# A change to a kernel

A Trainium2 kernel in raw Bass. Each change is traced through the code before it is run; then its result is given, and at the end why.

## The inputs

From the reference program:

~~~python
D_MODEL = 1024
BATCH = 1
SEQ = 256
DEPTH = 2
GRID_W = 64
CTX_LEN = 256
N_MIXERS = 3
EPS = 1e-6
ROPE_BASE = 10000.0
Q_BLOCK = 128
N_MOD = 6
MLA_HEADS = 8
MLA_NOPE = 128
MLA_ROPE = 64
MLA_V = 128
MLA_Q_RANK = 384
MLA_KV_RANK = 256
HG_HEADS = 8
HG_DK = D_MODEL // HG_HEADS
HG_DV = D_MODEL // HG_HEADS
HG_CHUNK = 64
DF_HEADS = 8
DF_DQK = D_MODEL // (2 * DF_HEADS)
DF_DV = 2 * DF_DQK
D_FF = -(-(8 * D_MODEL) // (3 * 256)) * 256
N_MLA = (DEPTH + N_MIXERS - 1) // N_MIXERS
N_HG = (DEPTH + N_MIXERS - 2) // N_MIXERS
N_DF = DEPTH // N_MIXERS
A_HEADS = 8
A_KV_HEADS = 2
A_GROUP = A_HEADS // A_KV_HEADS
A_HEAD_DIM = 64
A_WIDTH = A_HEADS * A_HEAD_DIM
A_KV_WIDTH = A_KV_HEADS * A_HEAD_DIM
A_SCALE = A_HEAD_DIM ** -0.5
ROPE_THETA = 10000.0
ROPE_FREQS = A_HEAD_DIM // 4
B_GROUPS = 4
B_WIDTH = D_MODEL // 2
B_GROUP_DIM = B_WIDTH // B_GROUPS
POOL_WINDOWS = (2, 4, 8, 16)
EVEN_IN = A_WIDTH + 2 * A_KV_WIDTH + B_WIDTH
EVEN_OUT = A_WIDTH + B_WIDTH
C_HEADS = 16
def setup_inputs(seed=0):
    out = dict(first_inputs(seed))
    for name, value in second_inputs(seed + 1).items():
        if name != "x":
            out[name + "_2"] = value
    return out
def setup_inputs(seed=0):
    import zlib
    import numpy as np
    out = dict(_drawn_inputs(seed))
    spreads = {}
    factors = {'norm1_w': 4.713,
     'norm2_w': 5.658,
     'mla_q_norm_w': 8.0,
     'mla_kv_norm_w': 8.0,
     'mla_qn_w': 8.0,
     'mla_qr_w': 8.0,
     'mla_kn_w': 8.0,
     'mla_kr_w': 8.0,
     'hg_o_norm_w': 25.567,
     'a_q_gain_2': 64.0,
     'a_k_gain_2': 63.711,
     'na_rel_bias_2': 27.593,
     'moe_b_group_2': 64.0,
     'moe_b_expert_2': 58.384,
     'ctx_2': 4.573,
     'c_ctx_2': 5.497,
     'ada_b_2': 8.0,
     'norm_mix_g_2': 6.349,
     'norm_ffn_g_2': 8.0,
     'pool_w_2': 4.028,
     'pool_scale_2': 8.0,
     'odd_w_in_2': 3.927,
     'odd_w_out_2': 3.906,
     'moe_w_group_2': 6.681,
     'moe_w_expert_2': 6.608,
     'moe_w1_2': 6.276,
     'moe_w3_2': 5.834,
     'moe_w2_2': 5.814}
    for name, (base, spread) in spreads.items():
        noise = np.random.default_rng([zlib.crc32(name.encode()), seed]).standard_normal(out[name].shape)
        drawn = base * np.exp(spread * noise) if base else spread * noise
        out[name] = jnp.asarray(drawn.astype(out[name].dtype))
    for name, factor in factors.items():
        out[name] = (out[name] * factor).astype(out[name].dtype)
    return out
~~~

## The kernel

This version passes the check below. Parts that the changes do not touch are left out, as marked.

~~~python
import math
from collections import namedtuple
import numpy as np
import concourse.bass as bass
from concourse import mybir
F32 = mybir.dt.float32
I32 = mybir.dt.int32
ALU = mybir.AluOpType
ACT = mybir.ActivationFunctionType
AX = mybir.AxisListType
P = 128
D = 1024
KD = D // P
S = 256
T = 2 * S
NT = T // P
# ... lines 17 to 20 left out
QR, KVR, ROPE = 384, 256, 64
MLA_IN = QR + KVR + ROPE
HD = 64
# ... lines 24 to 28 left out
NR = NG + NE
# ... lines 30 to 38 left out
FIRST = 8
# ... lines 40 to 48 left out
    at, out = 0, {}
# ... lines 50 to 54 left out
CON, NCON = places(CONSTS)
# ... lines 56 to 113 left out
        self.sem = nc.alloc_semaphore(name)
        self.base = base
    def at(self, n):
        return n + self.base
    def passed(self, n):
        self.base += n
class Chain:
    def __init__(self, eng, signal, turn=0, each=0):
        self.eng, self.counts, self.turn, self.each, self.n = eng, signal, turn, each, 0
    def __call__(self, ins):
        self.n += 1
        ins.then_inc(self.counts.sem, 1)
        self.eng.wait_ge(self.counts.sem, self.counts.at(self.turn * self.each + self.n))
def build(nc, io, out):
    act_, dve_, pe_ = nc.scalar, nc.vector, nc.tensor
# ... lines 129 to 131 left out
    A = sb("A", [P, KD, T])
    RING = sb("RING", [P, SLOTS, SLOT])
    BIG = sb("BIG", [P, FB * T])
    WORK = sb("WORK", [P, KD * T])
# ... lines 136 to 138 left out
    MODS = sb("MODS", [P, 4, 48, 2])
    GAIN = sb("GAIN", [P, 2, KD])
    CST = sb("CST", [P, CON["decay"][0]])
    SPARE = sb("SPARE", [P, 2, SLOT])
    V = sb("V", [P, NVEC])
    CS = sb("CS", [P, 2, KD, 32])
    SMALL = sb("SMALL", [P, 640])
# ... lines 146 to 149 left out
    PB = nc.alloc_psum_tensor("PB", [P, 8, T], F32)
    def con(name):
        return CST[:, CON[name][0]:CON[name][1]]
    def vec(name, a=0, b=None):
        x, y = VEC[name]
        return V[:, x + a:(y if b is None else x + b)]
    IDENT, ONES, PAIR, TURN, TRI = (con(n) for n in ("ident", "ones", "pair", "turn", "tri"))
    signals = {}
    def sig(name):
        if name not in signals:
            signals[name] = Signal(nc, name)
        return signals[name]
    loaded = [sig(f"loaded{s}") for s in range(SPOTS)]
    used = [sig(f"used{s}") for s in range(SPOTS)]
    for name in ("inputs_in", "stored", "dve_step", "act_step", "squared", "summed", "rooted", "normed",
                 "silu_made", "h_made", "drained", "projected", "scored", "peaked", "exped", "shared", "flipped",
                 "turned", "weighted", "carried", "staged", "gated", "forgot", "logged", "summed_up", "decayed",
                 "spread", "levelled", "levels_ready", "kx_flipped", "kx_copied", "state_made", "state_copied",
# ... lines 168 to 171 left out
                 "cleared", "mod_flipped", "inverted", "second_in", "cvec_in", "consts_in", "x_in", "late_in",
                 "silued", "chunk_made", "gained", "row_made", "row_squared", "row_rooted", "row_normed",
                 "row_flipped", "row_copied", "unit_made", "value_copied", "unit_squared", "unit_summed",
                 "unit_rooted", "unit_normed", "unit_flipped", "unit_copied", "mod_added", "bounded", "q_made",
                 "queried", "valued", "scanned", "level_exped", "read_in", "masked", "cross_made", "cross_copied",
                 "row_kept", "row_summed", "gains_in", "wide_in", "wide_silued", "dotted", "product_made", "piled",
                 "chunk_in0", "chunk_in1", "chunk_in2", "chunk_in3", "xg_copied", "h_flipped", "h_copied",
                 "y_copied", "weighed"):
        sig(name)
    def tile(s, k, n, at=0):
        return RING[:, s, at:at + k * n].rearrange("p (k n) -> p k n", k=k)
    def passed(**counts):
        for name, n in counts.items():
# ... lines 185 to 195 stand in the diff
        x = VEC["ada_b"][0] + 48 * layer
        return V[:, bass.ds(at + x, n)].unsqueeze(2).broadcast_to([P, n, 2])
    def chunk_products(bank, layer, a, w):
        for k in range(4):
            last = pe_.matmul(PB[32 * k:32 * k + 32, bank, :], CS[:, layer // 2, 4 * a + k, :], w[:, k * T:(k + 1) * T],
                              start=a == 0, stop=a == 1)
        return last
    def chunk_flips(bank, at, row):
        for m in range(4):
# ... lines 205 to 211 stand in the diff
            return MORE[:, (n - 5) * SLOT:(n - 4) * SLOT] if n < 7 else RING[:, 5, :]
# ... lines 213 to 235 stand in the diff
                        pe.wait_ge(sig("squared").sem, sig("squared").at(k // 2 + 1))
                    else:
                        pe.wait_ge(sig("staged").sem, sig("staged").at(k // 2 + 1))
# ... lines 239 to 254 stand in the diff
                act.wait_ge(sig("cvec_in").sem, sig("cvec_in").at(16))
                act_.activation(CS[:], CS[:], ACT.Silu).then_inc(sig("silued").sem, 1)
                act.wait_ge(sig("x_in").sem, sig("x_in").at(32))
# ... lines 258 to 274 stand in the diff
                    dve_.tensor_tensor(WORK[:, k * T:(k + 1) * T], X[:, k, :], X[:, k, :], ALU.mult) \
                        .then_inc(sig("staged").sem, 1)
                dve.wait_ge(sig("rooted").sem, sig("rooted").at(1))
                chain(dve_.reciprocal(ROOT[:, 0, :], ROOT[:, 0, :]))
# ... lines 279 to 300 stand in the diff
    def act_roots(act, items, n):
        act.wait_ge(sig("summed").sem, sig("summed").at(n + 1))
        for j, (src, _, _, total, _, width, r) in enumerate(items):
            w = src[0].shape[-1]
            last = act_.activation(ROOT[0:r, j, 0:w], total, ACT.Sqrt, bias=con("eps")[0:r], scale=1.0 / width)
        last.then_inc(sig("rooted").sem, 1)
    def first_rows(sp, w, before):
        sp.wait_ge(used[0].sem, used[0].at(before))
        sp.dma_start(RING[:, 0, :], w[0]).then_inc(loaded[0].sem, 16)
    def side_shares(sides):
        spots = [(j, x) for j in range(len(sides)) for x in range(2)]
        return spots[:len(sides)], spots[len(sides):]
    def side_dots(dve, of, sides, share, i, chunk):
        dots = 8 * len(sides)
        for j, x in share:
# ... lines 316 to 328 left out
            dve.sem_inc(used[s].sem, 1)
            if x == 1:
                dve_.tensor_tensor(MODS[:, side, bass.ds(4 * chunk, 4), :],
                                   DOTS[:, j, :].rearrange("p (n w) -> p n w", w=2),
                                   ada_bias(side, 4 * chunk, 4), ALU.add).then_inc(sig("mod_added").sem, 1)
    def boundary(product, gain, layer, shift, scale, t, free, rest, sides=(), begun=False):
        at = {name: signal.base for name, signal in signals.items()}
        def of(name, n):
            return signals[name].sem, at[name] + n
# ... lines 338 to 403 left out
        def act_part(act):
# ... lines 405 to 410 left out
            act_.activation(ROOT[:, 0, 0:t], PB[:, 0, 0:t], ACT.Sqrt, bias=con("eps"), scale=1.0 / D) \
                .then_inc(sig("rooted").sem, 1)
            for k in range(KD):
                act.wait_ge(*of("spread", k + 1))
                for w in range(streams):
                    last = act_.activation(A[:, k, half(w)], A[:, k, half(w)], ACT.Identity, bias=piece(layer, shift, k, w))
                last.then_inc(sig("normed").sem, 1)
        def dve_part(dve):
# ... lines 419 to 424 left out
            last.then_inc(sig("gained").sem, 1)
# ... lines 426 to 438 left out
            dve.wait_ge(*of("gained", 1))
            dve.wait_ge(*of("rooted", 1))
            dve_.reciprocal(ROOT[:, 0, 0:t], ROOT[:, 0, 0:t]).then_inc(sig("inverted").sem, 1)
            dve.wait_ge(*of("inverted", 1))
            for k in range(KD):
# ... lines 444 to 446 left out
                last.then_inc(sig("spread").sem, 1)
        def ready(pe, k):
            pe.wait_ge(*of("normed", k + 1))
        def multiplied(eng):
            if product:
                eng.wait_ge(*of("product_made", KD))
# ... lines 453 to 468 left out
    def side_tile(sp, s, side, i, a):
        sp.dma_start(RING[:, s, :], ada_of(side)[i, a]).then_inc(loaded[s].sem, 16)
# ... lines 471 to 476 left out
    def feed_rest(w13, sides, context=False):
        def rest(sp):
            for s in range(2):
                sp.dma_start(RING[:, s, :], w13[s]).then_inc(loaded[s].sem, 16)
            for c in sorted({side // 2 for side in sides}):
                sp.dma_start(WIDE[:, c].rearrange("p w k -> p (w k)"), io["cwide"][c]).then_inc(sig("wide_in").sem, 16)
# ... lines 483 to 486 left out
    def feed_forward(join, w13, w2, layer, t, context=False, sides=()):
# ... lines 488 to 491 left out
        def of(name, n):
            return signals[name].sem, signals[name].at(n)
        with nc.Block() as block:
            @block.sync
            def _(sp):
                def side_loads(share, i):
                    for j, x in share:
                        s = 2 + 2 * j + x
                        sp.wait_ge(used[s].sem, used[s].at(i))
                        side_tile(sp, s, sides[j], i, x)
                join.sp(sp)
                with sp.Fori(1, turns) as i:
                    for s in range(2):
                        sp.wait_ge(used[s].sem, used[s].at(i))
                        sp.dma_start(RING[:, s, :], w13[2 * i + s]).then_inc(loaded[s].sem, 16)
                        side_loads(shares[s], i)
                first_rows(sp, w2, turns)
                for share in shares:
                    side_loads(share, turns)
                if context:
                    sp.wait_ge(sig("inputs_in").sem, sig("inputs_in").at(16))
            @block.tensor
            def _(pe):
                def turn(i, first):
                    for s in range(2):
                        pe.wait_ge(loaded[s].sem, loaded[s].at(16 * (i + 1)))
                        pe.wait_ge(sig("h_made").sem, sig("h_made").at(2 * i + s - 1))
                        for j in range(2):
                            for k in range(KD):
                                if first and s + j == 0:
                                    join.ready(pe, k)
                                last = pe_.matmul(PB[:, 2 * s + j, 0:t], tile(s, KD, P, j * KD * P)[:, k, :],
                                                  A[:, k, 0:t], start=k == 0, stop=k == KD - 1)
                        last.then_inc(used[s].sem, 1)
                join.pe(pe)
                turn(0, True)
                with pe.Fori(1, turns) as i:
                    turn(i, False)
            @block.scalar
            def _(act):
                join.act(act)
                act.wait_ge(sig("wide_in").sem, sig("wide_in").at(16 * len(pairs)))
                for c in pairs:
                    act_.activation(WIDE[:, c], WIDE[:, c], ACT.Silu).then_inc(sig("wide_silued").sem, 1)
                with act.Fori(0, turns) as i:
                    for s in range(2):
                        act.wait_ge(used[s].sem, used[s].at(i + 1))
                        act.wait_ge(sig("h_made").sem, sig("h_made").at(2 * i + s - 1))
                        act_.activation(SIL[:, s, 0:t], PB[:, 2 * s, 0:t], ACT.Silu).then_inc(sig("silu_made").sem, 1)
            @block.vector
            def _(dve):
                join.dve(dve)
                dve.wait_ge(sig("wide_silued").sem, sig("wide_silued").at(len(pairs)))
                with dve.Fori(0, turns) as i:
                    for s in range(2):
                        side_dots(dve, of, sides, shares[s], i, i)
                        dve.wait_ge(sig("silu_made").sem, sig("silu_made").at(2 * i + s + 1))
                        dve_.tensor_tensor(hidden[:, 2 * i + s, 0:t], PB[:, 2 * s + 1, 0:t], SIL[:, s, 0:t],
                                           ALU.mult).then_inc(sig("h_made").sem, 1)
# ... lines 551 to 564 left out
    PEAK, SHARE = [SMALL[:, 0:8], SMALL[:, 16:24]], [SMALL[:, 8:16], SMALL[:, 24:32]]
    def own(at, k, n=T):
        a = OWN[:, at:at + k * n]
        return a if k == 1 else a.rearrange("p (k n) -> p k n", k=k)
    def first_key(t):
        return 0 if t < 2 else S
    def in_pair(x, n, d):
        return x.rearrange("p (j d n) -> p j d n", d=2, n=n)[:, :, d, :]
    def placed(x, n, d, t):
        return in_pair(x, n, 1 - d if t == 1 else d)
    def query_rows(h, t):
        r = (h + (t == 1)) % 2
# ... lines 577 to 586 stand in the diff
    def mla(gate_layer):
        scale = 1.0 / math.sqrt(P + ROPE)
        units, steps = 2 * NT, 65
        PBF = PB[:].rearrange("p a b -> p (a b)")
        W_IN = RINGF[:, 0:IN_COLS].rearrange("p (k n) -> p k n", k=KD)
        HALVES = [RINGF[:, at:at + HALF_COLS] for at in (IN_COLS, 0)]
        C5 = RS
        AF = A[:].rearrange("p k t -> p (k t)")
        NTOK = WORK[:, 0:2 * 768].rearrange("p (b n) -> p b n", b=2)
        HTOK = WORK[:, 1536:1536 + 2 * 1280].rearrange("p (b n) -> p b n", b=2)
# ... lines 597 to 604 left out
        LSUM, LROOT = (SMALL[:, 32 + 12 * i:44 + 12 * i].rearrange("p (t j) -> p t j", t=NT) for i in range(2))
        HSUM, HROOT = (SMALL[:, 64 + 32 * i:96 + 32 * i].rearrange("p (b j) -> p b j", b=2) for i in range(2))
        ROPES = SMALL[:, 384:384 + 4 * ROPE].rearrange("p (a t q) -> p a t q", a=2, t=2)
        HEAD_PEAK, HEAD_SHARE = (SMALL[:, 128 + 32 * i:160 + 32 * i].rearrange("p (b j) -> p b j", b=2) for i in range(2))
        cos_rows = con("cos_rows").rearrange("p (t q) -> p t q", t=2)
        sin_rows = con("sin_rows").rearrange("p (t q) -> p t q", t=2)
        row, qr_row = vec("mla_row"), vec("qr_row")
# ... lines 612 to 614 left out
        ROW = WORK[:, 6 * T:8 * T].rearrange("p (b t) -> p b t", b=2)
        def latent(t):
            return PBF[:, 2 * T * t:2 * T * t + MLA_IN]
        def own_rows(t):
            return slice(t * P, (t + 1) * P)
# ... lines 620 to 623 left out
        with nc.Block() as block:
            @block.sync
            def _(sp):
                sp.wait_ge(sig("row_made").sem, sig("row_made").at(NT))
                for c in (slice(0, HALF_COLS // 2), slice(HALF_COLS // 2, HALF_COLS)):
                    sp.dma_start(HALVES[1][:, c], io["mla_w_heads"][1, :, c]).then_inc(loaded[0].sem, 16)
                sp.dma_start(RING[:, 5, :], ada_of(0)[5, 0]).then_inc(loaded[5].sem, 16)
                sp.wait_ge(sig("unit_made").sem, sig("unit_made").at(4 * NT))
                for a in range(2):
                    sp.dma_start(RING[:, 3 + a, :], ada_of(0)[4, a]).then_inc(loaded[3 + a].sem, 16)
                sp.wait_ge(sig("unit_made").sem, sig("unit_made").at(8 * NT))
                sp.dma_start(RING[:, 2, :], ada_of(0)[5, 1]).then_inc(loaded[2].sem, 16)
                sp.dma_start(RING[:, 0, :], io["mla_w_o"][0]).then_inc(loaded[0].sem, 16)
                for h in range(2, HEADS):
                    for a in range(2):
                        s = side_spot(h, a)
                        sp.wait_ge(used[s].sem, used[s].at(h // 2))
                        sp.dma_start(RING[:, s, :], ada_of(0)[4 + h, a]).then_inc(loaded[s].sem, 16)
                sp.wait_ge(sig("late_in").sem, sig("late_in").at(32))
            @block.tensor
            def _(pe):
# ... lines 645 to 739 left out
                def side_flips(h):
                    pe.wait_ge(sig("drained").sem, sig("drained").at(h + 1))
                    chunk_flips(7, 0, ROW[:, h % 2, :]).then_inc(sig("mod_flipped").sem, 1)
# ... lines 743 to 752 left out
            def _(act):
# ... lines 754 to 771 left out
                def unit_out(u):
                    g, t, bank = u // NT, u % NT, 4 * (u % 2)
                    heads = slice(4 * g, 4 * g + 4)
                    for n, (dst, gain) in enumerate(((KNT[:, heads, own_rows(t)], vec("mla_kn")),
# ... lines 776 to 779 left out
                        act_.activation(dst, PB[:, bank + 1 + n, 0:blocks * P].rearrange("p (h n) -> p h n", h=blocks),
                                        ACT.Copy, scale=gain).then_inc(sig("unit_copied").sem, 1)
                for u in range(units):
# ... lines 783 to 787 left out
                    act_.activation(SQ[:, b, 0:2 * T], PBF[:, (bank + 1) * T:(bank + 3) * T], ACT.Square,
                                    scale=float(P) ** -0.5)
                    act.wait_ge(sig("unit_made").sem, sig("unit_made").at(4 * u + 4))
                    act_.activation(SQ[:, b, 2 * T:2 * T + S], PB[:, bank + 3, 0:S], ACT.Square,
                                    scale=float(ROPE) ** -0.5).then_inc(sig("unit_squared").sem, 1)
# ... lines 793 to 798 left out
                for h in range(HEADS):
                    bank, b = 3 * (h % 2), h % 2
                    act.wait_ge(sig("peaked").sem, sig("peaked").at(2 * h + 1))
                    for t in range(2):
                        last = act_.activation(PRB[b][:, t, :], PB[:, bank + t, :], ACT.Exp, bias=HEAD_PEAK[:, b, 4 + t:5 + t],
                                               scale=scale, accum_out=HEAD_SHARE[:, b, t:t + 1])
                    last.then_inc(sig("exped").sem, 1)
                    act.wait_ge(sig("peaked").sem, sig("peaked").at(2 * h + 2))
                    for t in range(2):
                        c = slice(t * S, (t + 1) * S)
                        last = act_.activation(PRB[b][:, 2, c], PB[:, bank + 2, c], ACT.Exp,
                                               bias=HEAD_PEAK[:, b, 6 + t:7 + t], scale=scale,
# ... lines 811 to 818 left out
                    act_.activation(ROW[:, b, :], PB[:, 7, :], ACT.Copy).then_inc(sig("drained").sem, 1)
                    act.wait_ge(sig("weighted").sem, sig("weighted").at(h + 1))
                    act_.activation(OT[:, h, :], PB[:, 6, :], ACT.Copy).then_inc(sig("carried").sem, 1)
            @block.vector
            def _(dve):
                chain = Chain(dve, sig("dve_step"))
# ... lines 825 to 850 left out
                for u in range(units):
# ... lines 852 to 854 left out
                    dve_.tensor_reduce(HSUM[:, b, 8:12], SQ[:, b, 2 * T:2 * T + S].rearrange("p (h n) -> p h n", n=ROPE),
                                       AX.X, ALU.add).then_inc(sig("unit_summed").sem, 1)
# ... lines 857 to 893 left out
                for h in range(HEADS):
# ... lines 895 to 901 left out
                    if h:
                        dve.wait_ge(sig("mod_flipped").sem, sig("mod_flipped").at(h))
                        dve_.tensor_tensor(MODS[:, 0, 12 + 4 * h:16 + 4 * h, :], PB[:, 7, 0:8].rearrange("p (n w) -> p n w", w=2),
                                           ada_bias(0, 12 + 4 * h, 4), ALU.add).then_inc(sig("mod_added").sem, 1)
# ... lines 906 to 913 left out
                dve.wait_ge(sig("mod_flipped").sem, sig("mod_flipped").at(HEADS))
                dve_.tensor_tensor(MODS[:, 0, 44:48, :], PB[:, 7, 0:8].rearrange("p (n w) -> p n w", w=2),
                                   ada_bias(0, 44, 4), ALU.add).then_inc(sig("mod_added").sem, 1)
# ... lines 917 to 923 left out
        passed(row_made=NT, row_squared=NT, row_rooted=NT, row_normed=NT, row_flipped=NT, row_copied=NT,
               unit_made=4 * units, value_copied=units, unit_squared=units, unit_summed=units, unit_rooted=units,
               unit_normed=2 * units, unit_flipped=3 * units, unit_copied=3 * units, scored=NT * n, peaked=2 * n,
               exped=2 * n, shared=2 * n, flipped=2 * n, turned=2 * n, weighted=n, carried=n, drained=n, mod_flipped=n,
# ... lines 928 to 930 left out
    def even_free(sp):
        for s in (2, 3, 4):
            sp.dma_start(RING[:, s, :], io["even_w_in_2"][s]).then_inc(loaded[s].sem, 16)
        sp.dma_start(EVEN_ROWS.rearrange("p i n -> p (i n)"), io["even_rows"]).then_inc(sig("gains_in").sem, 16)
        sp.dma_start(SIL[:].rearrange("p a b -> p (a b)")[:, 0:4 * P], io["pool_w_2"]).then_inc(sig("bias_in").sem, 16)
    def even_rest(sp):
        for s in range(2):
            sp.dma_start(RING[:, s, :], io["even_w_in_2"][s]).then_inc(loaded[s].sem, 16)
    def even_mixer(join, layer):
        QK = 2 * S + P
        KG, VB, QT, U, MIX = own(0, 2), own(2 * T, NT, P), own(3 * T, 4), own(7 * T, NT), own(11 * T, 1)
        scale, heads = float(HD) ** -0.5, 8
# ... lines 943 to 946 left out
        HEAD_PEAK, HEAD_SHARE = (SMALL[:, 128 + 32 * i:160 + 32 * i].rearrange("p (b j) -> p b j", b=2) for i in range(2))
# ... lines 948 to 959 left out
        with nc.Block() as block:
            @block.sync
            def _(sp):
                join.sp(sp)
                sp.wait_ge(sig("row_made").sem, sig("row_made").at(3 * NT))
                sp.dma_start(RING[:, 0, :], io["even_w_out_2"][0]).then_inc(loaded[0].sem, 16)
            @block.tensor
            def _(pe):
# ... lines 968 to 1049 left out
            def _(act):
# ... lines 1051 to 1057 left out
                for t in range(NT):
                    bank = 4 * (t % 2)
                    act.wait_ge(sig("row_made").sem, sig("row_made").at(3 * t + 1))
                    act_.activation(U[:, t, :], PB[:, bank + 2, :], ACT.Copy).then_inc(sig("row_kept").sem, 1)
# ... lines 1062 to 1074 left out
                for h in range(heads):
                    bank, b, r = 3 * (h % 2), h % 2, slice((h % 2) * HD, (h % 2 + 1) * HD)
                    for j in range(2):
                        act.wait_ge(sig("peaked").sem, sig("peaked").at(2 * h + j + 1))
                        for t in range(2):
                            x = slice(t * T, (t + 1) * T) if j == 0 else slice(2 * T + t * S, 2 * T + (t + 1) * S)
                            i = 2 * j + t
                            last = act_.activation(PRB[b][:, x], PBF[:, bank * T + x.start:bank * T + x.stop], ACT.Exp,
                                                   bias=HEAD_PEAK[:, b, 4 + i:5 + i], scale=scale,
                                                   accum_out=HEAD_SHARE[:, b, i:i + 1])
                        last.then_inc(sig("exped").sem, 1)
                    if h % 2 == 0:
                        act.wait_ge(sig("pooled").sem, sig("pooled").at(h // 2 + 1))
                        act_.activation(MIX, PB[:, 7, :], ACT.Copy).then_inc(sig("pool_copied").sem, 1)
# ... lines 1089 to 1102 left out
            def _(dve):
                join.dve(dve)
                chain = Chain(dve, sig("dve_step"))
# ... lines 1106 to 1111 left out
                for t in range(NT):
                    bank, b = 4 * (t % 2), t % 2
                    dve.wait_ge(sig("row_squared").sem, sig("row_squared").at(t + 1))
                    dve_.tensor_reduce(SUM[:, b, 0:10], by_head(SQ), AX.X, ALU.add).then_inc(sig("row_summed").sem, 1)
# ... lines 1116 to 1155 left out
        passed(row_made=3 * NT, row_kept=NT, row_squared=NT, row_summed=NT, row_rooted=NT, row_normed=NT, row_flipped=NT,
               row_copied=NT, gains_in=16, bias_in=16, pooled=4, pool_copied=4, projected=4, mixed=4, scored=NT * n, peaked=2 * n,
               exped=2 * n, shared=2 * n, flipped=2 * n, turned=2 * n, weighted=n, carried=n,
               dve_step=1 + 2 * NT + 2 + 4 * heads)
        return io["even_w_out_2"], KD, lambda i: OT[:, i, :], layer, 2, T
    def odd_early(sp):
        sp.dma_start(RING[:, 0, :], io["odd_w_in_2"][0, :, 0:2 * D]).then_inc(loaded[0].sem, 16)
        sp.dma_start(RING[:, 1, 0:D], io["odd_w_in_2"][0, :, 2 * D:3 * D]).then_inc(loaded[1].sem, 16)
    def odd_mixer(join, layer):
# ... lines 1165 to 1167 left out
        HEAD_PEAK, HEAD_SHARE = (SMALL[:, 64 * i:64 * i + 8].rearrange("p (b j) -> p b j", b=2) for i in range(2))
        w_in = io["odd_w_in_2"]
        scale = float(HD) ** -0.5
        bias = io["bias"].rearrange("m q (h k) -> m q h k", h=4)
# ... lines 1172 to 1175 left out
        with nc.Block() as block:
            @block.sync
            def _(sp):
                join.sp(sp)
                sp.dma_start(BI[:, :, 0:S], bias[0]).then_inc(sig("bias_in").sem, 16)
                for m in range(1, KD):
                    first_tile(sp, 1, m - 1)
                    sp.wait_ge(used[0].sem, used[0].at(m))
                    sp.dma_start(RING[:, 0, :], w_in[m, :, 0:2 * D]).then_inc(loaded[0].sem, 16)
                    sp.wait_ge(used[1].sem, used[1].at(m))
                    sp.dma_start(RING[:, 1, 0:D], w_in[m, :, 2 * D:3 * D]).then_inc(loaded[1].sem, 16)
                    sp.wait_ge(sig("biased").sem, sig("biased").at(2 * m))
                    sp.dma_start(BI[:, :, 0:S], bias[m]).then_inc(sig("bias_in").sem, 16)
                first_rows(sp, io["odd_w_out_2"], KD)
                first_tile(sp, 1, KD - 1)
            @block.tensor
            def _(pe):
# ... lines 1193 to 1253 left out
            def _(act):
                def stage(m):
                    act.wait_ge(used[0].sem, used[0].at(m + 1))
                    act_.activation(QB, PB[:, 4, 0:S], ACT.Copy)
                    act_.activation(KB, PB[:, 5, :], ACT.Copy).then_inc(sig("staged").sem, 1)
                def value(m):
                    act.wait_ge(used[1].sem, used[1].at(m + 1))
                    act_.activation(VB.rearrange("p a b -> p (a b)"), PB[:, 6, :], ACT.Copy) \
                        .then_inc(sig("value_copied").sem, 1)
                join.act(act)
                stage(0)
                value(0)
                for m in range(KD):
                    for i in range(2):
                        act.wait_ge(sig("peaked").sem, sig("peaked").at(2 * m + i + 1))
                        for t in range(2):
                            last = act_.activation(PRB[i][:, t, :], SC[:, 2 * i + t, :], ACT.Exp, bias=HEAD_PEAK[:, i, t:t + 1],
                                                   accum_out=HEAD_SHARE[:, i, t:t + 1])
                        last.then_inc(sig("exped").sem, 1)
                    for i in range(2):
                        act.wait_ge(sig("flipped").sem, sig("flipped").at(2 * m + i + 1))
                        act_.activation(PTB[i][:, :, 0:S], PB[:, 2 * i:2 * i + 2, :].rearrange("p a (b n) -> p (a b) n", b=2),
                                        ACT.Copy).then_inc(sig("turned").sem, 1)
                    if m + 1 < KD:
                        stage(m + 1)
                    act.wait_ge(sig("weighted").sem, sig("weighted").at(m + 1))
                    act_.activation(OT[:, m, 0:S], PB[:, 7, 0:S], ACT.Copy).then_inc(sig("carried").sem, 1)
                    if m + 1 < KD:
                        value(m + 1)
            @block.vector
            def _(dve):
                join.dve(dve)
                chain = Chain(dve, sig("dve_step"))
# ... lines 1287 to 1330 left out
    def hgrn2(join, layer):
# ... lines 1332 to 1375 left out
        def cross_tiles(d):
            early, late = slice(d * P, (d + 1) * P), slice((1 - d) * P, (2 - d) * P)
            return early, late
        with nc.Block() as block:
            @block.sync
            def _(sp):
                join.sp(sp)
                for h in range(2, HEADS):
                    for part, (a, b) in enumerate(HEAD_PARTS):
                        s = 3 * (h % 2) + part
                        sp.wait_ge(used[s].sem, used[s].at(h // 2))
                        sp.dma_start(head_part(h, part), io["hg_w_in"][h, :, a:b]).then_inc(loaded[s].sem, 16)
                for i, (s, parts) in enumerate(zip(OUT_SLOTS, ((0,), (1, 2), (3, 4), (5,)))):
                    for part in parts:
                        sp.wait_ge(used[part].sem, used[part].at(HEADS // 2))
                    sp.dma_start(RING[:, s, :], io["hg_w_o"][i]).then_inc(loaded[s].sem, 16)
            @block.tensor
            def _(pe):
# ... lines 1394 to 1451 left out
                def products(h, d):
# ... lines 1453 to 1468 left out
                    early, late = cross_tiles(d)
# ... lines 1470 to 1548 left out
            def _(act):
                join.act(act)
                act.wait_ge(sig("act_step").sem, sig("act_step").at(1))
                act_.activation(SMALL[:, 0:2 * KD], LBD, ACT.Sigmoid)
                act_.activation(SMALL[:, 2 * KD:4 * KD], LBD, ACT.Sigmoid, scale=-1.0).then_inc(sig("staged").sem, 1)
# ... lines 1554 to 1579 left out
                def out_squares(h):
# ... lines 1581 to 1586 left out
                    act_.activation(OROOT, OSUM, ACT.Sqrt, bias=con("eps")).then_inc(sig("unit_rooted").sem, 1)
                def out(h):
                    act.wait_ge(sig("unit_flipped").sem, sig("unit_flipped").at(h + 1))
                    act_.activation(OTH[:, h, :], PB[:, 7, S:T], ACT.Copy, scale=vec("hg_o")).then_inc(sig("unit_copied").sem, 1)
# ... lines 1591 to 1600 left out
                for h in range(HEADS):
# ... lines 1602 to 1624 left out
                    act_.activation(KXT.rearrange("p d a n -> p (d a n)"), PB[:, 6, :], ACT.Copy).then_inc(sig("kx_copied").sem, 1)
# ... lines 1626 to 1628 left out
                    act_.activation(ST.rearrange("p d n -> p (d n)"), PB[:, 6, 0:S], ACT.Copy).then_inc(sig("state_copied").sem, 1)
# ... lines 1630 to 1638 left out
            def _(dve):
                join.dve(dve)
                chain = Chain(dve, sig("dve_step"))
                dve_.tensor_tensor(LBD, lb[:, 2 * KD:4 * KD], lb[:, 0:2 * KD], ALU.subtract) \
                    .then_inc(sig("act_step").sem, 1)
# ... lines 1644 to 1716 left out
        passed(act_step=1, staged=1, bounded=1, forgot=n, gated=n, logged=n, q_made=n, queried=n, valued=n, scanned=2 * n,
               exped=2 * n, levelled=2 * n, level_exped=2 * n, decayed=2 * n, read_in=2 * n, levels_ready=2 * n,
               kx_flipped=n, kx_copied=n, state_made=n, state_copied=n, products=2 * n, masked=2 * n, attended=2 * n,
               cross_made=2 * n, cross_copied=2 * n, summed_up=n, unit_squared=n, unit_rooted=n, unit_normed=n,
               unit_flipped=n, unit_copied=n, dve_step=n + 1)
# ... lines 1722 to 1729 left out
    def first_tile(sp, moe, n):
        sp.dma_start(homes[n], io["moe_w"][moe][n // PARTS, n % PARTS]).then_inc(loaded[numbers[n]].sem, 16)
# ... lines 1732 to 1736 left out
    def experts_early(moe):
        def early(sp):
            sp.dma_start(ROUTER, io["router"][moe]).then_inc(sig("bias_in").sem, 16)
        return early
    def experts(join, layer, moe, t, by_rows):
# ... lines 1742 to 1785 left out
        def spot(e, part):
            n = PARTS * e + part
            return (n, 0) if n < 12 else (n - 12, 1) if n < 20 else (n - 8, 0)
# ... lines 1789 to 1799 left out
        with nc.Block() as block:
            def rounds(eng):
                eng.wait_ge(sig("rounds_in").sem, sig("rounds_in").at(1))
                return eng.value_load(ROUNDS[0:1, 0:1], min_val=1, max_val=t // CAP)
            @block.gpsimd
            def _(pool):
                join.multiplied(pool)
                nc.gpsimd.memset(Y2[:, 1, :], 0.0).then_inc(sig("cleared").sem, 1)
                nc.gpsimd.memset(SWT, 0.0).then_inc(sig("cleared").sem, 1)
                if by_rows:
                    def fetch(g, b):
                        pool.wait_ge(sig("indexed").sem, sig("indexed").at(g))
                        pool.sem_inc(sig("index_seen").sem, 1)
                        nc.gpsimd.indirect_dma_start(XG[:, b, :], None, token_rows,
                                                     bass.IndirectOffsetOnAxis(INDEX[b][:], 0)).then_inc(rows_in[b].sem, 16)
                    pool.wait_ge(sig("rows_kept").sem, sig("rows_kept").at(16 * nt))
                    fetch(1, 1)
                    every = rounds(pool)
                    with pool.Fori(0, every) as r, pool.Fori(0, turns) as i:
                        for b in range(2):
                            fetch(2 * (turns * r + i) + b + 2, b)
            @block.sync
            def _(sp):
# ... lines 1823 to 1853 left out
            def _(pe):
# ... lines 1855 to 1979 left out
            def _(act):
                join.act(act)
                act.wait_ge(sig("projected").sem, sig("projected").at(1))
                act_.activation(LOGITS, PB[0:NR, 0, 0:t], ACT.Copy).then_inc(sig("logits_kept").sem, 1)
# ... lines 1984 to 1986 left out
                for a in range(nt):
                    act.wait_ge(sig("token_flipped").sem, sig("token_flipped").at(a + 1))
                    act_.activation(ATK[:, a, :], PB[:, 2 + 2 * (a % 2):4 + 2 * (a % 2), :].rearrange("p a b -> p (a b)"),
                                    ACT.Copy).then_inc(sig("token_copied").sem, 1)
# ... lines 1991 to 2020 left out
                with act.Fori(0, every) as r, act.Fori(0, turns) as i:
                    turn = turns * r + i
                    for b in range(2):
# ... lines 2024 to 2032 left out
                        act_.activation(SWT[:, 0:t], PB[:, 3, 0:t], ACT.Copy).then_inc(sig("pick_copied").sem, 1)
# ... lines 2034 to 2039 left out
            def _(dve):
# ... lines 2041 to 2044 left out
                bias = vec("moe_b", moe * NR, (moe + 1) * NR).unsqueeze(1).broadcast_to([P, nt, NR])
# ... lines 2046 to 2085 left out
                def add(g, k):
# ... lines 2087 to 2121 left out
                with dve.Fori(0, every) as r:
# ... lines 2123 to 2144 left out
                    dve_.tensor_scalar(RK, RK, -float(CAP), None, ALU.add).then_inc(sig("rank_in").sem, 1)
                    dve.wait_ge(sig("rank_in").sem, sig("rank_in").at(r + 2))
                for k in range(2):
                    add(every * pairs, k)
        passed(bias_in=16, projected=1, token_flipped=nt, token_copied=nt, routed=1, ranked=1, peaked=1,
               group_exped=1, second_in=1, second_exped=1, dve_step=router_steps, rounds_in=1, cleared=2, logits_kept=1, logits_flipped=1,
# ... lines 2151 to 2157 left out
        with nc.Block() as block:
            @block.sync
            def _(sp):
                for s in counted:
                    sp.sem_clear(s.sem)
                    sp.sem_inc(s.sem, FIRST)
        for s in counted:
            s.base = FIRST
    def final_norm():
        with nc.Block() as block:
            @block.sync
            def _(sp):
                for k in range(0, KD, 2):
                    sp.wait_ge(sig("spread").sem, sig("spread").at(k + 2))
                    sp.dma_start(out.rearrange("(k p) t -> p k t", p=P)[:, k:k + 2], A[:, k:k + 2, 0:S]) \
                        .then_inc(sig("stored").sem, 16)
                sp.wait_ge(sig("stored").sem, sig("stored").at(16 * KD // 2))
            @block.scalar
            def _(act):
                act_.activation(ROOT[:, 0, 0:S], PB[:, 0, 0:S], ACT.Sqrt, bias=con("eps"), scale=1.0 / D) \
                    .then_inc(sig("rooted").sem, 1)
            @block.vector
            def _(dve):
                dve.wait_ge(sig("rooted").sem, sig("rooted").at(1))
                dve_.reciprocal(ROOT[:, 0, 0:S], ROOT[:, 0, 0:S]).then_inc(sig("inverted").sem, 1)
                dve.wait_ge(sig("inverted").sem, sig("inverted").at(1))
                for k in range(KD):
                    dve_.scalar_tensor_tensor(out=A[:, k, 0:S], in0=X[:, k, 0:S], scalar=vec("final", k, k + 1),
                                              in1=ROOT[:, 0, 0:S], op0=ALU.mult, op1=ALU.mult).then_inc(sig("spread").sem, 1)
        passed(rooted=1, inverted=1, spread=KD, stored=16 * KD // 2)
# ... lines 2188 to 2194 stand in the diff
    product = hgrn2(boundary(product, vec("norm1", KD, 2 * KD), 1, 0, 1, T, hgrn2_head(1), hgrn2_head(0),
                              (1, 2)), 1)
    product = feed_forward(boundary(product, vec("norm2", KD, 2 * KD), 1, 3, 4, S, feed_free((3,)),
                                    feed_rest(w13[1], (3,), True), begun=True), w13[1], w2[1], 1, S, True, sides=(3,))
    product = even_mixer(boundary(product, vec("mix", 0, KD), 2, 0, 1, T, even_free, even_rest, (3,)), 2)
    experts(boundary(product, vec("ffn", 0, KD), 2, 3, 4, T, experts_free(0, 0), experts_early(0)), 2, 0, T, True)
    product = odd_mixer(boundary(None, vec("mix", KD, 2 * KD), 3, 0, 1, T, nothing, odd_early), 3)
    experts(boundary(product, vec("ffn", KD, 2 * KD), 3, 3, 4, S, experts_free(1, 8), experts_early(1)), 3, 1, S, False)
    final_norm()
def experts_laid_out(i):
    w = np.empty((2, NE, PARTS, P, SLOT), np.float32)
    for m, name in enumerate(("moe_w1_2", "moe_w3_2")):
# ... lines 2207 to 2211 left out
def layouts(i):
# ... lines 2213 to 2227 left out
    vecs = {
        "norm1": blocks(i["norm1_w"]), "norm2": blocks(i["norm2_w"]), "mla_q": blocks(i["mla_q_norm_w"]),
# ... lines 2230 to 2233 left out
        "final": blocks(i["final_g_2"]), "ada_b": np.concatenate([blocks(i["ada_b"]), blocks(i["ada_b_2"])], axis=1),
# ... lines 2235 to 2243 left out
    bias = i["na_rel_bias_2"][0][:, row, col]
# ... lines 2245 to 2279 left out
def kernel(**inputs):
# ... lines 2281 to 2284 left out
    io = {n: nc.dram_tensor(n, a.shape, mybir.dt.from_np(a.dtype), kind="ExternalInput").ap()
# ... lines 2286 to 2290 left out
~~~

## The check

Each version is built for the chip and then run in the instruction-level simulator with its race detector on. The run must end, and the outputs must be finite and agree with the reference within bounds. A version can fail by a data race, a semaphore race, a deadlock, NaN or inf, wrong values, a read of memory that it has not written, or a refusal by the build. The simulator fills memory that was never written with NaN and refuses most reads of bytes that still belong to an earlier tile.

## Change 1, to the kernel above

~~~diff
--- before.py
+++ after.py
@@ -185,11 +185,9 @@
             signals[name].passed(n)
     def half(w):
         return slice(w * S, (w + 1) * S)
-    with nc.Block() as block:
-        @block.sync
-        def _(sp):
-            for s in signals.values():
-                sp.sem_inc(s.sem, FIRST)
+    def raise_share(eng, n):
+        for s in list(signals.values())[n::3]:
+            eng.sem_inc(s.sem, FIRST)
     def ada_of(layer):
         return io["ada_w"][layer] if layer == 0 else io["ada_rows"][layer - 1]
     def ada_bias(layer, at, n):
@@ -205,7 +203,7 @@
             last = pe_.matmul(PB[:, bank, at + 2 * m:at + 2 * m + 2], row[:, m * P:(m + 1) * P], con("stream"),
                               start=True, stop=True)
         return last
-    def opening(early):
+    def opening(latent_weights, head_weights):
         def spot(n):
             if n < 5:
                 return BIG[:, n * SLOT:(n + 1) * SLOT]
@@ -213,23 +211,34 @@
         late = CON[LATE][0]
         ROW = RS[:, 1:5, :]
         items = [([X[:, k, :] for k in range(KD)], None, None, PB[:, 0, :], ONES, D, P)]
+        order, flip_banks = (0, 2, 1, 3), (5, 6, 7, 0)
         with nc.Block() as block:
             @block.sync
             def _(sp):
-                sp.dma_start(CS[:].rearrange("p a b c -> p (a b c)"), io["cvec"]).then_inc(sig("cvec_in").sem, 16)
-                sp.dma_start(CST[:, 0:late], io["consts"]).then_inc(sig("consts_in").sem, 16)
+                def chunk(c):
+                    for a in range(2):
+                        sp.dma_start(spot(2 * c + a), ada_of(0)[c, a]).then_inc(sig(f"chunk_in{c}").sem, 16)
                 for w, name in enumerate(("xT", "ctxT")):
                     sp.dma_start(X[:, :, half(w)], io[name].rearrange("p (k t) -> p k t", k=KD)) \
                         .then_inc(sig("x_in").sem, 16)
-                for c in range(4):
-                    for a in range(2):
-                        sp.dma_start(spot(2 * c + a), ada_of(0)[c, a]).then_inc(sig(f"chunk_in{c}").sem, 16)
+                sp.dma_start(CST[:, 0:late], io["consts"]).then_inc(sig("consts_in").sem, 16)
+                sp.dma_start(CS[:].rearrange("p a b c -> p (a b c)"), io["cvec"]).then_inc(sig("cvec_in").sem, 16)
+                for c in order[:3]:
+                    chunk(c)
                 sp.dma_start(V[:], io["vecs"]).then_inc(sig("inputs_in").sem, 16)
-                early(sp)
+                latent_weights(sp, 0)
+                chunk(order[3])
+                for j in range(1, 4):
+                    latent_weights(sp, j)
+                head_weights(sp)
                 sp.dma_start(CST[:, late:CON["decay"][0]], io["consts_late"]).then_inc(sig("late_in").sem, 16)
                 sp.dma_start(SPARE[:, 0, 0:2 * 7 * HD], io["decay"]).then_inc(sig("late_in").sem, 16)
+            @block.gpsimd
+            def _(pool):
+                raise_share(pool, 0)
             @block.tensor
             def _(pe):
+                raise_share(pe, 1)
                 pe.wait_ge(sig("consts_in").sem, sig("consts_in").at(16))
                 for k in range(KD):
                     if k % 2 == 0:
@@ -239,16 +248,18 @@
                     last = pe_.matmul(PB[:, 0, :], ONES, WORK[:, k * T:(k + 1) * T], start=k == 0, stop=k == KD - 1)
                 last.then_inc(sig("summed").sem, 1)
                 pe.wait_ge(sig("silued").sem, sig("silued").at(1))
-                def turn_over(c):
-                    pe.wait_ge(sig("drained").sem, sig("drained").at(c + 1))
-                    chunk_flips(5, 8 * c, ROW[:, c, :]).then_inc(sig("mod_flipped").sem, 1)
-                for c in range(4):
+                def turn_over(n):
+                    pe.wait_ge(sig("drained").sem, sig("drained").at(n + 1))
+                    chunk_flips(flip_banks[n], 8 * order[n], ROW[:, order[n], :]).then_inc(sig("mod_flipped").sem, 1)
+                for n, c in enumerate(order):
+                    if n == 3:
+                        turn_over(2)
                     pe.wait_ge(sig(f"chunk_in{c}").sem, sig(f"chunk_in{c}").at(32))
                     for a in range(2):
                         last = chunk_products(1 + c, 0, a, spot(2 * c + a))
                     last.then_inc(sig("chunk_made").sem, 1)
-                    if c:
-                        turn_over(c - 1)
+                    if n in (1, 2):
+                        turn_over(n - 1)
                 turn_over(3)
             @block.scalar
             def _(act):
@@ -258,17 +269,26 @@
                 for k in range(0, KD, 2):
                     act_.activation(WORK[:, k * T:(k + 1) * T], X[:, k, :], ACT.Square).then_inc(sig("squared").sem, 1)
                 act.wait_ge(sig("consts_in").sem, sig("consts_in").at(16))
+                act_.activation(SMALL[:, 639:640], con("eps"), ACT.Sqrt)
                 act_roots(act, items, 0)
-                for c in range(4):
-                    act.wait_ge(sig("chunk_made").sem, sig("chunk_made").at(c + 1))
-                    act_.activation(ROW[:, c, :], PB[:, 1 + c, :], ACT.Copy).then_inc(sig("drained").sem, 1)
-                act.wait_ge(sig("gained").sem, sig("gained").at(1))
-                act.wait_ge(sig("spread").sem, sig("spread").at(KD))
-                for k in range(KD):
-                    act_.activation(A[:, k, half(1)], A[:, k, half(1)], ACT.Identity,
-                                    bias=piece(0, 0, k, 1), scale=GAIN[:, 1, k:k + 1])
+                def drain(n):
+                    act.wait_ge(sig("chunk_made").sem, sig("chunk_made").at(n + 1))
+                    act_.activation(ROW[:, order[n], :], PB[:, 1 + order[n], :], ACT.Copy).then_inc(sig("drained").sem, 1)
+                def shift(n):
+                    act.wait_ge(sig("gained").sem, sig("gained").at(n + 1))
+                    act.wait_ge(sig("spread").sem, sig("spread").at(KD))
+                    for k in range(4 * n, 4 * n + 3):
+                        last = act_.activation(A[:, k, half(1)], A[:, k, half(1)], ACT.Identity,
+                                               bias=piece(0, 0, k, 1), scale=GAIN[:, 1, k:k + 1])
+                    last.then_inc(sig("act_step").sem, 1)
+                for n in range(3):
+                    drain(n)
+                shift(0)
+                drain(3)
+                shift(1)
             @block.vector
             def _(dve):
+                raise_share(dve, 2)
                 chain = Chain(dve, sig("dve_step"))
                 dve.wait_ge(sig("x_in").sem, sig("x_in").at(32))
                 for k in range(1, KD, 2):
@@ -279,22 +299,27 @@
                 for k in range(KD):
                     dve_.tensor_tensor(A[:, k, :], X[:, k, :], ROOT[:, 0, :], ALU.mult).then_inc(sig("spread").sem, 1)
                 dve.wait_ge(sig("inputs_in").sem, sig("inputs_in").at(16))
-                dve.wait_ge(sig("mod_flipped").sem, sig("mod_flipped").at(4))
-                chain(dve_.tensor_tensor(MODS[:, 0, 0:16, :], PB[:, 5, 0:32].rearrange("p (n w) -> p n w", w=2),
-                                         vec("ada_b", 0, 16).unsqueeze(2).broadcast_to([P, 16, 2]), ALU.add))
-                for w in range(2):
-                    last = dve_.scalar_tensor_tensor(
-                        out=GAIN[:, w, :], in0=MODS[:, 0, KD:2 * KD, w], scalar=1.0, in1=vec("norm1", 0, KD),
-                        op0=ALU.add, op1=ALU.mult)
-                last.then_inc(sig("gained").sem, 1)
-                dve.wait_ge(sig("gained").sem, sig("gained").at(1))
-                dve.wait_ge(sig("spread").sem, sig("spread").at(KD))
-                for k in range(KD):
-                    last = dve_.tensor_scalar(A[:, k, half(0)], A[:, k, half(0)], GAIN[:, 0, k:k + 1],
-                                              piece(0, 0, k, 0), ALU.mult, ALU.add)
-                last.then_inc(sig("normed").sem, 1)
+                for n in range(2):
+                    for j in range(2):
+                        c = order[2 * n + j]
+                        dve.wait_ge(sig("mod_flipped").sem, sig("mod_flipped").at(2 * n + j + 1))
+                        chain(dve_.tensor_tensor(MODS[:, 0, 4 * c:4 * c + 4, :],
+                                                 PB[:, flip_banks[2 * n + j], 8 * c:8 * c + 8].rearrange("p (n w) -> p n w", w=2),
+                                                 vec("ada_b", 4 * c, 4 * c + 4).unsqueeze(2).broadcast_to([P, 4, 2]), ALU.add))
+                    ks = slice(4 * n, 4 * n + 4)
+                    for w in range(2):
+                        last = dve_.scalar_tensor_tensor(
+                            out=GAIN[:, w, ks], in0=MODS[:, 0, KD + 4 * n:KD + 4 * n + 4, w], scalar=1.0,
+                            in1=vec("norm1", 4 * n, 4 * n + 4), op0=ALU.add, op1=ALU.mult)
+                    last.then_inc(sig("gained").sem, 1)
+                    dve.wait_ge(sig("gained").sem, sig("gained").at(n + 1))
+                    dve.wait_ge(sig("spread").sem, sig("spread").at(KD))
+                    for k, w in [(k, 0) for k in range(4 * n, 4 * n + 4)] + [(4 * n + 3, 1)]:
+                        last = dve_.tensor_scalar(A[:, k, half(w)], A[:, k, half(w)], GAIN[:, w, k:k + 1],
+                                                  piece(0, 0, k, w), ALU.mult, ALU.add)
+                    last.then_inc(sig("normed").sem, 1)
         passed(cvec_in=16, consts_in=16, x_in=32, inputs_in=16, silued=1, squared=KD // 2, staged=KD // 2, summed=1,
-               rooted=1, chunk_made=4, drained=4, mod_flipped=4, dve_step=2, spread=KD, gained=1, normed=1,
+               rooted=1, chunk_made=4, drained=4, mod_flipped=4, dve_step=5, act_step=2, spread=KD, gained=2, normed=2,
                chunk_in0=32, chunk_in1=32, chunk_in2=32, chunk_in3=32)
     def piece(layer, i, k, w):
         return MODS[:, layer, KD * i + k, w:w + 1]
@@ -577,10 +602,10 @@
         return slice(r * HD, (r + 1) * HD)
     RINGF = RING[:].rearrange("p a b -> p (a b)")
     IN_COLS, HALF_COLS = KD * MLA_IN, 2 * T + 2 * T + 3 * T + 3 * S
-    def mla_early(sp):
-        for j in range(4):
-            c = slice(j * IN_COLS // 4, (j + 1) * IN_COLS // 4)
-            sp.dma_start(RINGF[:, c], io["mla_w_in"][:, c]).then_inc(loaded[0].sem, 16)
+    def mla_latents(sp, j):
+        c = slice(j * IN_COLS // 4, (j + 1) * IN_COLS // 4)
+        sp.dma_start(RINGF[:, c], io["mla_w_in"][:, c]).then_inc(loaded[0].sem, 16)
+    def mla_heads(sp):
         for c in (slice(0, HALF_COLS // 2), slice(HALF_COLS // 2, HALF_COLS)):
             sp.dma_start(RINGF[:, IN_COLS:IN_COLS + HALF_COLS][:, c], io["mla_w_heads"][0, :, c]) \
                 .then_inc(loaded[1].sem, 16)
@@ -2188,7 +2213,7 @@
     def nothing(sp):
         pass
     w13, w2 = io["ffn_w13"], io["ffn_w2"]
-    opening(mla_early)
+    opening(mla_latents, mla_heads)
     product = mla(0)
     product = feed_forward(boundary(product, vec("norm2", 0, KD), 0, 3, 4, T, feed_free((1, 2)), feed_rest(w13[0], (1, 2))),
                            w13[0], w2[0], 0, T, sides=(1, 2))
~~~

### Trace

1. Hunks in order.
 - The opening raise `Block` on `sync` goes; `raise_share(eng, n)` adds FIRST = 8 to every third signal.
 - `opening` takes two loaders, with `order = (0, 2, 1, 3)` and `flip_banks = (5, 6, 7, 0)`.
 - Sync reorders its DMAs. Pool, PE and DVE each raise a share.
 - PE runs chunks in the new order and puts each flip in its own bank.
 - ACT adds a Sqrt into SMALL[:, 639:640] and splits the shift into two parts that count `act_step`.
 - DVE makes MODS, GAIN and A in two halves.
 - `passed` changes dve_step to 5, act_step to 2, gained to 2 and normed to 2.
 - `mla_early` splits into `mla_latents` and `mla_heads`; the call follows.

2. Raise coverage. Slices 0::3, 1::3 and 2::3 partition the list if it does not grow between the three calls. Could a body create a new name? The names used are x_in, consts_in, cvec_in, chunk_in0..3, inputs_in, late_in, squared, staged, summed, rooted, silued, drained, mod_flipped, chunk_made, gained, spread, normed, act_step and dve_step, plus `loaded`. Those whose creation is printed precede `opening`, and appending would not move earlier indices anyway. Each existing signal gets 8 exactly once.

3. Could a wait pass before its raise, now that no barrier orders the raise before the increments? Every threshold is 8 + n, so the unraised total must stay below it.
 - x_in: wait 40, DMAs give 32. With the raise and one incomplete DMA, at most 8 + 31 = 39. Both are needed.
 - chunk_in c: wait 40, DMAs give 32; same result.
 - consts_in, cvec_in, inputs_in: wait 24, DMA gives 16.
 - squared and staged: lowest wait 9, total 4.
 - drained, chunk_made, mod_flipped: lowest wait 9, total 4.
 - spread: the only wait is 16, total 8.
 - gained: waits 9 and 10, total 2.
 - dve_step: waits 9 to 13; the chain issues one increment and then waits, so it never runs ahead.
 - summed, rooted, silued: wait 9, total 1.

 No threshold can be met without the raise. With it, the n increments named are needed, and each compute signal's increments come from one engine in order. The met set is therefore the same whichever comes last. This is the place a semaphore check would look hardest.

4. Could a raise wait behind something it must release? PE and DVE raise before their first wait, and Pool does nothing else. No cycle arises. Signals first waited in `mla` are raised inside the opening Block, whose end separates the phases; loaded[0] and late_in are not waited on within the opening.

5. Sync loads. Chunk order 0, 2, 1, 3 uses spots (0,1), (4,5), (2,3), (6,7). `latent_weights(sp, 0)` goes before chunk 3. Do the ring bytes collide with spot 7, which is RING[:, 5, :]? IN_COLS = 8·704 = 5632 and HALF_COLS = 1024+1024+1536+768 = 4352, ending at 9984. A slot is 2048 elements (two KD·P tiles), so slot 5 starts at 10240. They are disjoint. The four latents still add 16 each to loaded[0], in order j = 0..3, and the heads add 32 to loaded[1]. MORE's definition is left out, and its use is unchanged.

6. PE trips.
 - n=0, c=0: products into bank 1, chunk_made 1.
 - n=1, c=2: bank 3, chunk_made 2, then turn_over(0) waits drained 1 and flips ROW[0] into bank 5, columns 0..7.
 - n=2, c=1: bank 2, chunk_made 3, then turn_over(1) puts ROW[2] in bank 6, columns 16..23.
 - n=3: turn_over(2) first, drained 3, ROW[1] in bank 7, columns 8..15; then chunk 3 in bank 4, chunk_made 4.
 - Last: turn_over(3), drained 4, ROW[3] in bank 0, columns 24..31.

 ACT's drain(n) reads bank 1 + order[n] into ROW[order[n]]: banks 1, 3, 2, 4. These agree.

7. Bank 0 held the squared sums. Is its overwrite ordered after the Sqrt read in `act_roots`? PE waits drained 4, incremented by an ACT instruction after `act_roots`, and the Trainium skill gives ACT's queue as strict FIFO. DVE's wait on rooted also follows that read, and the path from drained reaches PE after it. Closed. The flip matmuls use start=True and stop=True, so cleared bits in the bank harm nothing.

8. PSUM collisions while DVE reads. At mod_flipped 1 DVE reads bank 5; PE may be in 6, 7, 4 or 0, and ACT in 2 or 3. At mod_flipped 2 it reads bank 6, last written by turn_over(1). In the second half it reads bank 7 after mod_flipped 3 and bank 0 after mod_flipped 4, when PE has nothing left. Separate flip banks are just what permits the early read. No pair shares a bank.

9. DVE values. n=0: chunks 0 and 2 fill MODS 0:4 and 8:12. GAIN[:, w, 0:4] reads MODS KD+0..KD+3 = 8..11, filled. `piece(0, 0, k, w)` for k = 0..3 reads MODS 0..3, filled. n=1: chunks 1 and 3 fill 4:8 and 12:16; GAIN 4:8 reads 12..15 and the pieces read 4..7. The PSUM slice `8 * c:8 * c + 8` matches the flip's column. Each MODS write is followed by a chain wait, so reads see landed data.

10. Coverage of A. DVE does half 0 for k = 0..3 plus (3, 1), then k = 4..7 plus (7, 1). ACT's `range(4 * n, 4 * n + 3)` does half 1 for 0, 1, 2 and 4, 5, 6. All sixteen pieces are scaled once, each after spread reaches 16.

11. ACT against DVE. While ACT reads GAIN[:, 1, 0:3] and MODS 0..2, DVE may write GAIN columns 4..7 and MODS 4:8, 12:16: disjoint elements. `gained` comes from the second GAIN write, after the first on DVE's in-order queue. A shift reads only columns covered by its own count.

12. Deadlock. shift(0) needs gained 1, which needs mod_flipped 2, which needs drained 2 and chunk_made 3; all come before shift(0) on ACT or independently on PE. PE's turn_over(2) needs drained 3, also issued before shift(0). drain(3) follows shift(0), and turn_over(3) waits for it with nothing circular. shift(1) needs gained 2, hence mod_flipped 4, hence drained 4, already issued.

13. The warming Sqrt reads `con("eps")` after consts_in, the same wait that guards its use as bias, and writes the last column of 640, which nothing in this Block reads. One input column to one output column is legal on ACT.

14. Counts. dve_step: one reciprocal plus four MODS writes = 5. act_step 2, gained 2, normed 2, the rest unchanged. hgrn2's `act_step` at(1) uses the shifted base. Consistent.

15. Weighing. Values, banks and counts hold. The riskiest new access is the concurrent raise, closed by thresholds of at least 9 against unraised totals below them; a detector stricter than that reasoning is the remaining doubt. The bank 0 flip is closed by the wait on drained 4. The forecast is a pass.

Verdict before the run: it passes the check (chance of passing: 80 in 100).

### Result

The version passed the check. It also gave the right result on a Trainium2 chip.

## Why change 1 passed

A near version failed with a data race:

~~~text
PsumBankConflict: PSUM bank conflict (core 0): DVE READ(PB) and the earlier PE WRITE(PB) both use PSUM bank 5, partitions 0-31, and nothing orders them: the earlier instruction is PE instruction #40 and engine DVE is only synchronized with PE instructions through #28.
Prior Instruction I-229 :  PE Matmult out=[dt.float32@PB_set+2582:[[4096, 128], [1, 2]]] in=[dt.float32@CST_set+720:[[3287, 128], [1, 2]], dt.float32@RS_set+1920:[[2560, 128], [1, 128]]] start_tensor_calc=True stop_tensor_calc=True tile_size=(128, 128) tile_position=(0, 0)  update:S[mod_flipped]++1
[cut]
~~~

From that version to this one:

~~~diff
--- before.py
+++ after.py
@@ -212,5 +212,5 @@
         ROW = RS[:, 1:5, :]
         items = [([X[:, k, :] for k in range(KD)], None, None, PB[:, 0, :], ONES, D, P)]
-        order = (0, 2, 1, 3)
+        order, flip_banks = (0, 2, 1, 3), (5, 6, 7, 0)
         with nc.Block() as block:
             @block.sync
@@ -251,5 +251,5 @@
                 def turn_over(n):
                     pe.wait_ge(sig("drained").sem, sig("drained").at(n + 1))
-                    chunk_flips(5, 8 * order[n], ROW[:, order[n], :]).then_inc(sig("mod_flipped").sem, 1)
+                    chunk_flips(flip_banks[n], 8 * order[n], ROW[:, order[n], :]).then_inc(sig("mod_flipped").sem, 1)
                 for n, c in enumerate(order):
                     if n == 3:
@@ -305,5 +305,5 @@
                         dve.wait_ge(sig("mod_flipped").sem, sig("mod_flipped").at(2 * n + j + 1))
                         chain(dve_.tensor_tensor(MODS[:, 0, 4 * c:4 * c + 4, :],
-                                                 PB[:, 5, 8 * c:8 * c + 8].rearrange("p (n w) -> p n w", w=2),
+                                                 PB[:, flip_banks[2 * n + j], 8 * c:8 * c + 8].rearrange("p (n w) -> p n w", w=2),
                                                  vec("ada_b", 4 * c, 4 * c + 4).unsqueeze(2).broadcast_to([P, 4, 2]), ALU.add))
                     ks = slice(4 * n, 4 * n + 4)
~~~

The easiest place to break is DVE reading flips early. DVE waits `sig("mod_flipped").at(2 * n + j + 1)` and reads the first flip, while PE goes on to the next. `flip_banks = (5, 6, 7, 0)` gives each flip a bank of its own, used by both PE's `chunk_flips` and DVE's `PB[:, flip_banks[2 * n + j], ...]`.

The near version kept all flips in bank 5. Its message names the PE write at offset 2582. Bank 5 starts at 5·512 = 2560, so this is column 22: chunk 2, the last matmul of `turn_over(1)`. PE has issued 8 + 8 + 8 + 4 = 28 matmuls by the end of `turn_over(0)`, then 8 products and 4 flips make 40. DVE was synchronized through #28, the flip that counts mod_flipped 1, so its read is that of chunk 0, columns 0 to 7; the next read waits for mod_flipped 2, which is #40. The columns are disjoint; the bank is not. The PSUM page gives the rule: two engines at once in one bank and 32-partition quadrant collide, whatever the address. The kernel before waited for all four flips, `at(4)`, before reading.

Bank 0, reused for the last flip, is safe because `turn_over(3)` waits for drained 4, which follows `act_roots` on ACT.

The trace in hindsight. The forecast was right. Step 8 decided it, with step 7 for bank 0.

Step 8 is false in "PE may be in 6, 7, 4 or 0" while DVE reads bank 5. After `turn_over(0)` PE runs chunk 1 into bank 2, so 2 belongs in the list. Bank 0 does not: `turn_over(3)` needs drained 4, `drain(3)` follows `shift(0)`, and that needs gained 1, which DVE raises after that read. The right list is 2, 6, 7, 4, and the conclusion stands.

Step 11 makes the same slip: while ACT is in `shift(0)`, DVE may write MODS 4:8, but not MODS 12:16 or GAIN columns 4..7. Those writes need mod_flipped 4, hence drained 4, and `drain(3)` follows `shift(0)` on ACT. The elements are disjoint in any case, so its conclusion stands too.

Step 5 rests on a left-out `MORE` and a `SLOT` inferred as 2048. The pass settles step 15's doubt about the detector and the concurrent raises.

To carry over. When a change lets one engine read PSUM results before the other has written the rest, check that the later writes go to a different bank (or quadrant) or wait for the read, since disjoint columns of one bank still collide.
